# A change to a kernel

A Trainium2 kernel in Tile for eight cores. Each change is traced through the code before it is run; then its result is given, and at the end why.

## The reference

~~~python
import jax, jax.numpy as jnp
from jax import lax
import numpy as np
D_MODEL = 2048
BATCH = 1
SEQ = 256
DEPTH = 2
D_CONV = D_MODEL // 2
CONV_WIDTH = 31
D_POOL = D_MODEL // 2
POOL_WINDOWS = (2, 4, 8, 16)
POOL_GROUP = D_POOL // len(POOL_WINDOWS)
D_SHORT = D_MODEL
SHORT_WIDTH = 3
D_FF = -(-8 * D_MODEL // (3 * 256)) * 256
N_EVEN = (DEPTH + 1) // 2
N_ODD = DEPTH // 2
EPS = 1e-6
kernel_name = 'hybrid_conformer_pool_shortconv_block'
def rms_norm(x, g):
    xf = x.astype(jnp.float32)
    y = xf * lax.rsqrt(jnp.mean(xf * xf, axis=-1, keepdims=True) + EPS)
    return (y * g.astype(jnp.float32)).astype(x.dtype)
def layer_norm(x, g, b):
    xf = x.astype(jnp.float32)
    mu = jnp.mean(xf, axis=-1, keepdims=True)
    xc = xf - mu
    var = jnp.mean(xc * xc, axis=-1, keepdims=True)
    y = xc * lax.rsqrt(var + EPS) * g.astype(jnp.float32) + b.astype(jnp.float32)
    return y.astype(x.dtype)
def causal_depthwise_conv(x, w):
    k, c = w.shape
    return lax.conv_general_dilated(
        x, w[:, None, :].astype(x.dtype), window_strides=(1,),
        padding=[(k - 1, 0)], dimension_numbers=('NWC', 'WIO', 'NWC'),
        feature_group_count=c)
def multiscale_pool(v, w_pool, scale):
    b, s, _ = v.shape
    vf = v.astype(jnp.float32)
    cnt_pos = jnp.arange(s) + 1
    outs = []
    for g, w in enumerate(POOL_WINDOWS):
        xg = vf[..., g * POOL_GROUP:(g + 1) * POOL_GROUP]
        cs = jnp.cumsum(xg, axis=1)
        lag = jnp.pad(cs, ((0, 0), (w, 0), (0, 0)))[:, :s]
        cnt = jnp.minimum(cnt_pos, w).astype(jnp.float32)[None, :, None]
        outs.append((cs - lag) / cnt - xg)
    p = jnp.stack(outs, axis=2).astype(v.dtype)
    p = jnp.einsum('bsgc,gcd->bsgd', p, w_pool).reshape(b, s, D_POOL)
    return p * scale
def conv_pool_mixer(x, norm_g, w_in, conv_w, conv_b, ln_g, ln_b, w_pool, pool_scale, w_out):
    h = rms_norm(x, norm_g)
    u = h @ w_in
    a_val = u[..., :D_CONV]
    a_gate = u[..., D_CONV:2 * D_CONV]
    b_in = u[..., 2 * D_CONV:]
    a = a_val * jax.nn.sigmoid(a_gate)
    a = causal_depthwise_conv(a, conv_w) + conv_b
    a = jax.nn.silu(layer_norm(a, ln_g, ln_b))
    p = multiscale_pool(b_in, w_pool, pool_scale)
    return jnp.concatenate([a, p], axis=-1) @ w_out
def short_conv_mixer(x, norm_g, w_in, conv_w, w_out):
    h = rms_norm(x, norm_g)
    u = h @ w_in
    gate_b = u[..., :D_SHORT]
    gate_c = u[..., D_SHORT:2 * D_SHORT]
    v = u[..., 2 * D_SHORT:]
    y = gate_b * causal_depthwise_conv(gate_c * v, conv_w)
    return y @ w_out
def swiglu(h, w_gate, w_up, w_down):
    return (jax.nn.silu(h @ w_gate) * (h @ w_up)) @ w_down
def _normal(k, shape, fan_in):
    return jax.random.normal(k, shape, jnp.float32) * (fan_in ** -0.5)
def setup_float32(seed: int = 0) -> dict:
    key = jax.random.key(0)
    ks = jax.random.split(key, 20)
    d = D_MODEL
    x = jax.random.normal(ks[0], (BATCH, SEQ, d), jnp.float32)
    mix_norm_e = 1.0 + 0.02 * jax.random.normal(ks[1], (N_EVEN, d), jnp.float32)
    w_in_e = _normal(ks[2], (N_EVEN, d, 2 * D_CONV + D_POOL), d)
    conv_w_e = _normal(ks[3], (N_EVEN, CONV_WIDTH, D_CONV), CONV_WIDTH)
    conv_b_e = 0.02 * jax.random.normal(ks[4], (N_EVEN, D_CONV), jnp.float32)
    ln_g_e = 1.0 + 0.02 * jax.random.normal(ks[5], (N_EVEN, D_CONV), jnp.float32)
    ln_b_e = 0.02 * jax.random.normal(ks[6], (N_EVEN, D_CONV), jnp.float32)
    w_pool_e = _normal(ks[7], (N_EVEN, len(POOL_WINDOWS), POOL_GROUP, POOL_GROUP), POOL_GROUP)
    pool_scale_e = 1.0 + 0.02 * jax.random.normal(ks[8], (N_EVEN, D_POOL), jnp.float32)
    w_out_e = _normal(ks[9], (N_EVEN, D_CONV + D_POOL, d), D_CONV + D_POOL)
    mix_norm_o = 1.0 + 0.02 * jax.random.normal(ks[10], (N_ODD, d), jnp.float32)
    w_in_o = _normal(ks[11], (N_ODD, d, 3 * D_SHORT), d)
    conv_w_o = _normal(ks[12], (N_ODD, SHORT_WIDTH, D_SHORT), SHORT_WIDTH)
    w_out_o = _normal(ks[13], (N_ODD, D_SHORT, d), D_SHORT)
    ffn_norm = 1.0 + 0.02 * jax.random.normal(ks[14], (DEPTH, d), jnp.float32)
    w_gate = _normal(ks[15], (DEPTH, d, D_FF), d)
    w_up = _normal(ks[16], (DEPTH, d, D_FF), d)
    w_down = _normal(ks[17], (DEPTH, D_FF, d), D_FF)
    final_norm = 1.0 + 0.02 * jax.random.normal(ks[18], (d,), jnp.float32)
    return {'x': x, 'mix_norm_e': mix_norm_e, 'w_in_e': w_in_e, 'conv_w_e': conv_w_e,
            'conv_b_e': conv_b_e, 'ln_g_e': ln_g_e, 'ln_b_e': ln_b_e, 'w_pool_e': w_pool_e,
            'pool_scale_e': pool_scale_e, 'w_out_e': w_out_e, 'mix_norm_o': mix_norm_o,
            'w_in_o': w_in_o, 'conv_w_o': conv_w_o, 'w_out_o': w_out_o, 'ffn_norm': ffn_norm,
            'w_gate': w_gate, 'w_up': w_up, 'w_down': w_down, 'final_norm': final_norm}
def reference_float32(x, mix_norm_e, w_in_e, conv_w_e, conv_b_e, ln_g_e, ln_b_e, w_pool_e,
              pool_scale_e, w_out_e, mix_norm_o, w_in_o, conv_w_o, w_out_o, ffn_norm,
              w_gate, w_up, w_down, final_norm):
    h = x
    for i in range(DEPTH):
        j = i // 2
        if i % 2 == 0:
            h = h + conv_pool_mixer(h, mix_norm_e[j], w_in_e[j], conv_w_e[j], conv_b_e[j],
                                    ln_g_e[j], ln_b_e[j], w_pool_e[j], pool_scale_e[j],
                                    w_out_e[j])
        else:
            h = h + short_conv_mixer(h, mix_norm_o[j], w_in_o[j], conv_w_o[j], w_out_o[j])
        h = h + swiglu(rms_norm(h, ffn_norm[i]), w_gate[i], w_up[i], w_down[i])
    return rms_norm(h, final_norm)
_drawn_inputs = setup_float32
def setup_float32(seed=0):
    import zlib
    import numpy as np
    out = dict(_drawn_inputs(seed))
    spreads = {}
    factors = {'mix_norm_e': 2.921,
     'ln_g_e': 19.951,
     'ln_b_e': 21.259,
     'pool_scale_e': 4.055,
     'mix_norm_o': 2.696,
     'ffn_norm': 2.831,
     'final_norm': 8.082,
     'conv_b_e': 4.981}
    for name, (base, spread) in spreads.items():
        noise = np.random.default_rng([zlib.crc32(name.encode()), seed]).standard_normal(out[name].shape)
        drawn = base * np.exp(spread * noise) if base else spread * noise
        out[name] = __import__('jax').numpy.asarray(drawn.astype(out[name].dtype))
    for name, factor in factors.items():
        out[name] = (out[name] * factor).astype(out[name].dtype)
    return out
def setup_inputs():
    return {k: jnp.asarray(v).astype(jnp.bfloat16) for k, v in setup_float32(0).items()}
def reference(**inputs):
    out = reference_float32(**{k: v.astype(jnp.float32) for k, v in inputs.items()})
    return jax.tree.map(lambda v: v.astype(jnp.bfloat16), out)
~~~

## The kernel

This version passes the check below. Parts that the changes do not touch are left out, as marked.

~~~python
import numpy as np
import concourse.bass as bass
from concourse import mybir
BF = mybir.dt.bfloat16
F32 = mybir.dt.float32
ALU = mybir.AluOpType
ACT = mybir.ActivationFunctionType
S8 = ("core_a", "core_b", "hbm")
T = 128
EPS = 1e-6
def input_shard_spec():
    return {
        "conv_w_e": (None, None, S8),
# ... lines 14 to 19 stand in the diff
        "w_out_o": (None, None, S8),
        "ffn_norm": (None, S8),
        "w_gate": (None, None, S8),
        "w_up": (None, None, S8),
        "w_down": (None, None, S8),
        "final_norm": (S8,),
# ... lines 26 to 36 left out
def kernel(tc, ins, outs):
# ... lines 38 to 43 left out
    pid = nc.sync.partition_id()
# ... lines 45 to 54 left out
    def wload(o, i, after=None):
# ... lines 56 to 77 left out
    with (
        tc.sbuf_pool(name="keep", bufs=1) as keep,
        tc.sbuf_pool(name="tmp", bufs=2) as tmp,
        tc.psum_pool(name="psA", bufs=4) as psA,
        tc.psum_pool(name="psB", bufs=2) as psB,
        tc.psum_pool(name="psC", bufs=2) as psC,
    ):
# ... lines 85 to 88 left out
        epst = keep.tile([128, 1], F32, name="epst")
        spinw = keep.tile([128, 128], BF, name="spinw")
        warm = keep.tile([128, 1], F32, name="warm")
        vec1 = keep.tile([128, 16], F32, name="vec1")
# ... lines 93 to 99 stand in the diff
        h = [keep.tile([128, 2, T], F32, name=f"h{s}") for s in range(2)]
        hg = [keep.tile([128, 2, T], F32, name=f"hg{s}") for s in range(2)]
        htok = [hg[s][:].rearrange("p j t -> p (j t)") for s in range(2)]
        statr = [keep.tile([8, 2 * T], F32, name=f"statr{s}") for s in range(2)]
        pr = [keep.tile([128, 8, T], BF, name=f"pr{s}") for s in range(2)]
        ar = [keep.tile([128, 8, T], BF, name=f"ar{s}") for s in range(2)]
        hr = [[keep.tile([128, 8, 2 * T], BF, name=f"hr0_{s}") for s in range(2)],
              [keep.tile([128, 8, 2 * T + 2], BF, name=f"hr1_{s}") for s in range(2)]]
        hr.append(hr[0])
        sr = [[keep.tile([8, 2 * T], BF, name=f"sr{l}_{s}") for s in range(2)] for l in range(3)]
        fsr = [keep.tile([128, 8, 2], F32, name=f"fsr{s}") for s in range(2)]
        g0r = [keep.tile([128, 8, 3 * T], BF, name=f"g0r{s}") for s in range(2)]
        g1r = [keep.tile([128, 8, 2 * T], BF, name=f"g1r{s}") for s in range(2)]
        ghr = [keep.tile([128, 4, T], BF, name=f"ghr{s}") for s in range(2)]
        yr = [[pr[s], ar[s]] for s in range(2)]
        fr = hr[1]
        shared = [*statr, *pr, *ar, *hr[0], *hr[1], *sr[0], *sr[1], *sr[2], *g0r, *g1r, *ghr, *fsr]
        gu0 = keep.tile([128, 16, 2, 384], BF, name="gu0")
        gu1 = keep.tile([128, 16, 2, 320], BF, name="gu1")
        wd = keep.tile([128, 8, 5, 256], BF, name="wd")
        wdh = keep.tile([128, 4, 256], BF, name="wdh")
        wo_e = keep.tile([128, 16, 256], BF, name="wo_e")
# ... lines 122 to 125 left out
        ) as cc, tc.manual_schedule(engines={mybir.EngineType.PE, mybir.EngineType.Pool, mybir.EngineType.DVE, mybir.EngineType.Activation}):
            held = {}
            def bcast(dst, src, pattern, hold=None, flush=True, **kw):
                key = hold if hold is not None else "one"
# ... lines 130 to 133 left out
                g[1] += cc.remote_dma_broadcast_einops(dst, src, remote_sem=g[0], repeat=pattern, **kw)
                g[2].append(dst)
                if flush:
                    cc.wait_inc(g[0], g[1], acquire=g[2])
# ... lines 138 to 154 stand in the diff
                    return win[:, bass.ds(pid * 128 + base, 128)].rearrange("(k p) c -> p k c", p=128)
                sc, gp = nc.scalar, nc.gpsimd
                for q in range(2):
                    wload(xt[0][:, 1024 * q:1024 * q + 1024], x2[0:128, 1024 * q:1024 * q + 1024])
                sc.dma_start(out=ident[:], in_=ident_d[:])
                sc.dma_start(out=vrow1[:], in_=ins["mix_norm_e"][0].rearrange("(a b) -> a b", b=128))
                sc.dma_start(out=vrowa[:], in_=ins["conv_w_e"][0])
                nc.vector.memset(spinw[:], 0.0)
                nc.vector.memset(epst[:], EPS)
                nc.vector.memset(warm[:], 0.0)
                sc.activation(warm[:], warm[:], ACT.Sigmoid)
# ... lines 166 to 196 stand in the diff
                    for k0, k1 in chunks:
                        ks = slice(k0, k1)
                        wload(gu1[:, ks, 0, :], g_[:, ks, 384:704], after)
                        wload(gu1[:, ks, 1, :], u_[:, ks, 384:704], after)
                def load_d(l, after=None):
                    d_ = ins["w_down"][l]
                    for r in range(8):
                        wload(wd[:, r, :, :], d_[704 * r:704 * r + 640, :].rearrange("(t p) c -> p t c", p=128), after)
                    dh = d_.rearrange("(r q) c -> r q c", q=704)[:, 640:704, :]
                    for a in range(4):
                        wload(wdh[:, a, :], dh[:, 16 * a:16 * a + 16, :], after)
                load_g0(0)
                load_g1(0, CHUNKS)
                load_d(0)
                nc.sync.dma_start(out=identf[:], in_=identf_d[:])
                nc.sync.dma_start(out=gfin[:], in_=ins["final_norm"][:].partition_broadcast(128))
# ... lines 213 to 215 left out
                wps = psC.tile([128, 128], F32, name="wps", tag="C")
                def spin(n):
                    for _ in range(n):
# ... lines 219 to 222 left out
                def xsq(s):
                    junk = xT[s][:].rearrange("p k t -> p (k t)")
                    ssq = ssqs[s] = tmp.tile([128, 2], F32, name="ssq")
                    nc.vector.scalar_tensor_tensor(junk[:, 0:1024], xt[s][:, 0:1024], 1.0, xt[s][:, 0:1024], op0=ALU.mult, op1=ALU.mult, accum_out=ssq[:, 0:1])
                    nc.scalar.activation(junk[:, 1024:2048], xt[s][:, 1024:2048], ACT.Square, accum_out=ssq[:, 1:2])
                def xrstd(s):
                    rst = tmp.tile([128, 1], F32, name="rst")
                    nc.vector.tensor_tensor(rst[:], ssqs[s][:, 0:1], ssqs[s][:, 1:2], op=ALU.add)
                    nc.vector.tensor_scalar(rst[:], rst[:], 1.0 / 2048, EPS, op0=ALU.mult, op1=ALU.add)
                    rsq = tmp.tile([128, 1], F32, name="rsq")
# ... lines 233 to 240 stand in the diff
                            nc.tensor.matmul(px[:, i, :], xt[s][:, 128 * k:128 * k + 128], dg[s][:], start=True, stop=True)
                        if k4 in on_dve:
                            g4 = vec1[:, 4 * k4:4 * k4 + 4].unsqueeze(2).to_broadcast([128, 4, T])
                            nc.vector.tensor_tensor(xT[s][:, 4 * k4:4 * k4 + 4, :], px[:], g4, op=ALU.mult)
                        else:
# ... lines 246 to 253 stand in the diff
                            eng.mul(diag[:, k, :], ident[:], veca[:, k:k + 1])
                        else:
                            eng.tensor_scalar(diag[:, k, :], ident[:], veca[:, k:k + 1], None, op0=ALU.mult)
                def xown():
                    pxo = psC.tile([128, 2, 2, T], BF, name="pxo", tag="C")
                    for s in range(2):
                        for j in range(2):
                            nc.tensor.transpose(pxo[:, s, j, :], xo[:, s, 128 * j:128 * j + 128], ident[:])
                    for s in range(2):
                        nc.scalar.copy(h[s][:], pxo[:, s])
                def xgain():
# ... lines 265 to 273 stand in the diff
                    return sg
                def val(s):
                    pv = psB.tile([128, T], F32, name="pv", tag="B")
                    for k in range(16):
                        nc.tensor.matmul(pv[:], wv[:, k, :], xT[s][:, k, :], start=k == 0, stop=k == 15)
                    return pv
                def glu(s, pv, sg):
                    nc.vector.tensor_tensor(aext[:, 30 + T * s:30 + T * s + T], pv[:], sg[:], op=ALU.mult)
                ac = [early.tile([128, T], F32, name=f"ac{s}") for s in range(2)]
                st = [early.tile([128, 2 * T], BF, name=f"st{s}") for s in range(2)]
                lnv = [{} for s in range(2)]
                def conv(s):
                    pc = psC.tile([128, T], F32, name="pc", tag="C")
                    for k in range(31):
                        nc.tensor.matmul(pc[:], diag[:, k, :], aext[:, T * s + k:T * s + k + T], start=k == 0, stop=k == 30)
                    nc.scalar.activation(st[s][:, 0:T], pc[:], ACT.Identity, bias=vec[:, 0:1])
                    nc.scalar.activation(st[s][:, T:2 * T], pc[:], ACT.Square, bias=vec[:, 0:1])
                    nc.vector.tensor_scalar(ac[s][:], pc[:], vec[:, 0:1], None, op0=ALU.add)
                def stats(s):
                    pst = psC.tile([128, 2 * T], F32, name="pst", tag="C")
                    for i in range(2):
                        nc.tensor.matmul(pst[:, T * i:T * i + T], ones[:], st[s][:, T * i:T * i + T], start=True, stop=True)
# ... lines 296 to 312 stand in the diff
                    nc.tensor.matmul(ps[:], ones8s[:], statr[s][:], start=True, stop=True)
                    return ps
                def ln_a(s, ps, m2=None):
                    if m2 is None:
                        m2 = tmp.tile([128, T], F32, name="m2")
                        nc.scalar.activation(m2[:], ps[:, 0:T], ACT.Square)
                    xc = tmp.tile([128, T], F32, name="xc")
                    nc.vector.tensor_tensor(xc[:], ac[s][:], ps[:, 0:T], op=ALU.subtract)
                    va = tmp.tile([128, T], F32, name="va")
                    nc.vector.tensor_tensor(va[:], ps[:, T:2 * T], m2[:], op=ALU.subtract)
                    nc.vector.tensor_scalar(va[:], va[:], 0.0, EPS, op0=ALU.max, op1=ALU.add)
                    sd = tmp.tile([128, T], F32, name="sd")
                    rsqrt(tmp, sd[:], va[:], [128, T])
                    return xc, sd
                def ln_b(s, xc, sd, mid=None):
                    nc.vector.tensor_tensor(xc[:], xc[:], sd[:], op=ALU.mult)
                    sg = tmp.tile([128, T], F32, name="sg2")
                    nc.scalar.activation(sg[:], xc[:], ACT.Sigmoid, scale=vec[:, 1:2], bias=vec[:, 2:3])
                    y = tmp.tile([128, T], F32, name="y")
                    nc.vector.tensor_scalar(y[:], xc[:], vec[:, 1:2], vec[:, 2:3], op0=ALU.mult, op1=ALU.add)
                    if mid is not None:
                        mid()
# ... lines 335 to 351 stand in the diff
                nc.scalar.copy(vec1[:], vps1[:])
                vpsa = psC.tile([128, 31], BF, name="vpsa", tag="C")
                nc.tensor.transpose(vpsa[:], vrowa[:], ident[0:31, 0:31])
                nc.scalar.copy(veca[:], vpsa[:])
                spin(14)
# ... lines 357 to 363 stand in the diff
                pv0 = val(0)
# ... lines 365 to 392 stand in the diff
                GC = (0, 4, 2)
                sent = [None]
                def resid(s, po, l):
                    hb = tmp.tile([128, 2, T], BF, name="hb")
                    for j in range(2):
                        sent[0] = nc.vector.scalar_tensor_tensor(hb[:, j, :], po[:, j, :], gv[:, GC[l] + j:GC[l] + j + 1], hg[s][:, j, :], op0=ALU.mult, op1=ALU.add)
                    bcast(hr[l][s][:, :, 0:2 * T], hb[:].rearrange("p j t -> p (j t)"), "R p f -> S p R f")
                    nc.vector.tensor_tensor(h[s][:], h[s][:], po[:], op=ALU.add)
                    hq = tmp.tile([128, 2, T], BF, name="hq", tag="hq")
                    nc.scalar.activation(hq[:], h[s][:], ACT.Square)
                    def send():
                        pss = psC.tile([128, T], F32, name="pss", tag="C")
                        for j in range(2):
                            nc.tensor.matmul(pss[:], ones[:], hq[:, j, :], start=j == 0, stop=j == 1)
                        srow = tmp.tile([1, 2 * T], BF, name="srow2")
                        nc.vector.tensor_copy(srow[:, 0:T], pss[0:1, :])
                        nc.vector.tensor_tensor(srow[:, T:2 * T], pss[0:1, :], srow[:, 0:T], op=ALU.subtract)
                        bcast(sr[l][s][:], srow[:], "R p f -> S (R p) f")
                        if l < 2:
                            for j in range(2):
                                nc.vector.tensor_scalar(hg[s][:, j, :], h[s][:, j, :], gv[:, GC[l + 1] + j:GC[l + 1] + j + 1], None, op0=ALU.mult)
                    return send
                def rnorm(l, s):
                    pr_ = psC.tile([128, T], F32, name="prn", tag="C")
                    for i in range(2):
                        nc.tensor.matmul(pr_[:], ones[0:8, :], sr[l][s][:, T * i:T * i + T], start=i == 0, stop=i == 1)
                    R = tmp.tile([128, T], F32, name="R")
                    vs = tmp.tile([128, T], F32, name="vs")
                    nc.vector.tensor_scalar(vs[:], pr_[:], 2048 * EPS, None, op0=ALU.add)
                    rsqrt(tmp, R[:], vs[:], [128, T])
                    return R
                def hk(l, s, k):
                    return hr[l][s][:, k // 2, T * (k % 2):T * (k % 2) + T]
                def bc3(R, n):
                    return R[:].unsqueeze(1).to_broadcast([128, n, T])
                def gu_group0(l, s, mid):
                    pg = psA.tile([128, 3, T], F32, name="pg0", tag="A")
                    pu = psA.tile([128, 3, T], F32, name="pu0", tag="A")
                    for q, (k0, k1) in enumerate(CHUNKS):
                        for i, ps in enumerate((pg, pu)):
                            for m in range(3):
                                for k in range(k0, k1):
                                    nc.tensor.matmul(ps[:, m, :], gu0[:, k, i, 128 * m:128 * m + 128], hk(l, s, k), start=k == 0 and m == 0, stop=k == 15 and m == 2)
                        for f in mid.get(q, ()):
                            f()
                    R = Rs[s]
                    gr = tmp.tile([128, 3, T], BF, name="gr")
                    nc.vector.tensor_tensor(gr[:], pg[:], bc3(R, 3), op=ALU.mult)
                    nc.scalar.activation(gr[:], gr[:], ACT.Silu)
                    ur = tmp.tile([128, 3, T], BF, name="ur")
                    nc.vector.tensor_tensor(ur[:], pu[:], bc3(R, 3), op=ALU.mult)
                    nc.vector.tensor_tensor(ur[:], ur[:], gr[:], op=ALU.mult)
                    bcast(g0r[s][:], ur[:].rearrange("p m t -> p (m t)"), "R p f -> S p R f", hold=s, flush=False)
                def gu_group1(l, s, R, mid=()):
# ... lines 447 to 456 left out
                    for k in range(16):
                        for i in range(2):
                            nc.tensor.matmul(pg[64 * i:64 * i + 64, 2, :], gu1[:, k, i, 256:320], hk(l, s, k), start=False, stop=k == 15)
                    ur = tmp.tile([128, 2, T], BF, name="ur1")
                    nc.vector.tensor_tensor(ur[:], pu[:], bc3(R, 2), op=ALU.mult)
                    gr = tmp.tile([128, 3, T], BF, name="gr1")
                    gh = tmp.tile([64, T], BF, name="gh")
                    uh = tmp.tile([64, T], BF, name="uh")
                    nc.vector.tensor_tensor(gr[:, 0:2, :], pg[:, 0:2, :], bc3(R, 2), op=ALU.mult)
                    nc.scalar.activation(gr[:, 0:2, :], gr[:, 0:2, :], ACT.Silu)
                    nc.vector.tensor_tensor(gh[:], pg[0:64, 2, :], R[0:64, :], op=ALU.mult)
                    nc.scalar.activation(gh[:], gh[:], ACT.Silu)
                    nc.vector.tensor_tensor(uh[:], pg[64:128, 2, :], R[64:128, :], op=ALU.mult)
                    nc.vector.tensor_tensor(ur[:], ur[:], gr[:, 0:2, :], op=ALU.mult)
                    bcast(g1r[s][:], ur[:].rearrange("p m t -> p (m t)"), "R p f -> S p R f", hold=s, flush=False)
                    nc.vector.tensor_tensor(uh[:], uh[:], gh[:], op=ALU.mult)
# ... lines 473 to 513 stand in the diff
                win_o = ins["w_in_o"][0]
                for sec in (1, 2, 0):
                    v_ = win_o[:, bass.ds(pid * 256 + 2048 * sec, 256)].rearrange("(k p) c -> p k c", p=128)
                    for q in range(4):
                        ks = slice(4 * q, 4 * q + 4)
                        wload(wi[:, ks, sec, :], v_[:, ks, :])
# ... lines 520 to 529 stand in the diff
                    ks = ktiles(s)
                    for j in range(2):
                        for i, (w_, a_) in enumerate(ks):
                            nc.tensor.matmul(po[:, j, :], w_[:, 128 * j:128 * j + 128], a_, start=i == 0, stop=i == len(ks) - 1)
                        if j == 0 and snd is not None:
                            snd()
# ... lines 536 to 589 stand in the diff
                    nc.vector.reduce_sum(tot[:], fsr[s][:], axis=mybir.AxisListType.XY)
                    nc.scalar.activation(tot[:], tot[:], ACT.Sqrt, scale=1.0 / 2048, bias=epst[:, 0:1])
                    tr = tmp.tile([128, 1], F32, name="tr")
                    nc.vector.reciprocal(tr[:], tot[:])
                    for q in range(4):
                        rs = slice(2 * q, 2 * q + 2)
                        nc.vector.tensor_scalar(fr[s][:, rs, 0:256], fr[s][:, rs, 0:256], tr[:, 0:1], None, op0=ALU.mult)
# ... lines 597 to 600 left out
                for s in range(2):
                    ks = ktiles(s)
                    fs = tmp.tile([128, 2], F32, name="fs")
                    for c, cs in enumerate((slice(0, 128), slice(128, 256))):
                        w = cs.stop - cs.start
                        pf = psB.tile([128, w], F32, name="pf", tag="B")
# ... lines 607 to 620 left out
~~~

## The check

Each version is built for the chip and then run in the instruction-level simulator with its race detector on. The run must end, and the outputs must be finite and agree with the reference within bounds. A version can fail by a data race, a semaphore race, a deadlock, NaN or inf, wrong values, a read of memory that it has not written, or a refusal by the build. The simulator fills memory that was never written with NaN and refuses most reads of bytes that still belong to an earlier tile. Tile gives a tile its slot at its first write; tiles of one tag take their slots in the order in which the code first writes them, while other ready work may be reordered; a deadlock over slots is found when the kernel is built.

## Change 1, to the kernel above

~~~diff
--- before.py
+++ after.py
@@ -14,6 +14,8 @@
         "conv_b_e": (None, S8),
         "ln_g_e": (None, S8),
         "ln_b_e": (None, S8),
+        "w_pool_e": (None, ("core_a", "core_b"), None, "hbm"),
+        "pool_scale_e": (None, S8),
         "w_out_e": (None, None, S8),
         "mix_norm_o": (None, S8),
         "conv_w_o": (None, None, S8),
@@ -93,7 +95,7 @@
         vrow1 = keep.tile([16, 128], BF, name="vrow1")
         veca = keep.tile([128, 31], F32, name="veca")
         vrowa = keep.tile([31, 128], BF, name="vrowa")
-        NV = 23
+        NV = 16
         vrow = keep.tile([NV, 128], BF, name="vrow")
         vec = keep.tile([128, NV], F32, name="vec")
         gfin = keep.tile([128, 256], BF, name="gfin")
@@ -138,17 +140,16 @@
                     del held[key]
             with tc.sbuf_pool(name="early", bufs=1) as early:
                 xt = [early.tile([128, 2048], BF, name=f"xt{s}") for s in range(2)]
-                xo = early.tile([128, 2, 256], BF, name="xo")
+                xo = wd[:, 7, 0:2, :]
                 xT = [early.tile([128, 16, T], BF, name=f"xT{s}") for s in range(2)]
                 diag = early.tile([128, 31, 128], BF, name="diag")
                 wv = early.tile([128, 16, 128], BF, name="wv")
                 wg = early.tile([128, 16, 128], BF, name="wg")
-                wb = early.tile([128, 16, 128], BF, name="wb")
-                wp = early.tile([128, 4, 2, 256], BF, name="wp")
+                wb = early.tile([128, 16, 256], BF, name="wb")
+                wp = early.tile([128, 2, 128], BF, name="wp")
                 band = early.tile([128, 2, 256], BF, name="band")
                 aext = early.tile([128, 30 + 256], BF, name="aext")
-                bt = [early.tile([128, 128], BF, name=f"bt{s}") for s in range(2)]
-                p2 = [xT[s][:, 0:8, :] for s in range(2)]
+                bt = [early.tile([128, 256], BF, name=f"bt{s}") for s in range(2)]
                 x2 = ins["x"][0]
                 win = ins["w_in_e"][0]
                 def winsec(base):
@@ -166,31 +167,31 @@
                 gp.dma_start(out=vrow[0:1, :], in_=ins["conv_b_e"][:])
                 gp.dma_start(out=vrow[1:2, :], in_=ins["ln_g_e"][:])
                 gp.dma_start(out=vrow[2:3, :], in_=ins["ln_b_e"][:])
-                gp.dma_start(out=vrow[3:11, :], in_=ins["pool_scale_e"][0].rearrange("(a b) -> a b", b=128))
-                gp.dma_start(out=vrow[11:15, :], in_=ins["ffn_norm"].rearrange("l (a b) -> (l a) b", b=128))
-                gp.dma_start(out=vrow[15:17, :], in_=ins["mix_norm_o"][0].rearrange("(a b) -> a b", b=128))
-                gp.dma_start(out=vrow[17:23, :], in_=ins["conv_w_o"][0].rearrange("k (a b) -> (k a) b", b=128))
+                gp.dma_start(out=vrow[3:4, :], in_=ins["pool_scale_e"][:])
+                gp.dma_start(out=vrow[4:8, :], in_=ins["ffn_norm"].rearrange("l (a b) -> (l a) b", b=128))
+                gp.dma_start(out=vrow[8:10, :], in_=ins["mix_norm_o"][0].rearrange("(a b) -> a b", b=128))
+                gp.dma_start(out=vrow[10:16, :], in_=ins["conv_w_o"][0].rearrange("k (a b) -> (k a) b", b=128))
                 wload(wg[:], winsec(1024))
                 wload(wv[:], winsec(0))
                 wload(xt[1][:], x2[128:256, :])
-                wload(wb[:], winsec(2048))
+                wb_d = win[:, bass.ds((pid // 2) * 256 + 2048, 256)].rearrange("(k p) c -> p k c", p=128)
+                for k0 in (0, 8):
+                    wload(wb[:, k0:k0 + 8, :], wb_d[:, k0:k0 + 8, :])
                 wload(band[:], bands[bass.ds(pid, 1)].rearrange("o p s t -> (o p) s t"))
-                wload(xo[:], x2[:, bass.ds(pid * 256, 256)].rearrange("(s p) c -> p s c", p=128))
-                wpv = ins["w_pool_e"][0].rearrange("g (i p) c -> p g i c", p=128)
-                for g0 in range(0, 4, 2):
-                    wload(wp[:, g0:g0 + 2], wpv[:, g0:g0 + 2])
+                wload(wp[:], ins["w_pool_e"][0, 0].rearrange("(i p) c -> p i c", p=128))
+                wload(xo, x2[:, bass.ds(pid * 256, 256)].rearrange("(s p) c -> p s c", p=128))
                 window[0] = 704 << 10
                 woe = ins["w_out_e"][0].rearrange("(k p) c -> p k c", p=128)
                 for k0 in (8, 12, 0, 4):
                     wload(wo_e[:, k0:k0 + 4, :], woe[:, k0:k0 + 4, :])
                 CHUNKS = ((0, 4), (4, 7), (7, 10), (10, 13), (13, 16))
-                def load_g0(l):
+                def load_g0(l, chunks=CHUNKS, after=None):
                     g_ = ins["w_gate"][l].rearrange("(k p) c -> p k c", p=128)
                     u_ = ins["w_up"][l].rearrange("(k p) c -> p k c", p=128)
-                    for k0, k1 in CHUNKS:
+                    for k0, k1 in chunks:
                         ks = slice(k0, k1)
-                        wload(gu0[:, ks, 0, :], g_[:, ks, 0:384])
-                        wload(gu0[:, ks, 1, :], u_[:, ks, 0:384])
+                        wload(gu0[:, ks, 0, :], g_[:, ks, 0:384], after)
+                        wload(gu0[:, ks, 1, :], u_[:, ks, 0:384], after)
                 def load_g1(l, chunks, after=None):
                     g_ = ins["w_gate"][l].rearrange("(k p) c -> p k c", p=128)
                     u_ = ins["w_up"][l].rearrange("(k p) c -> p k c", p=128)
@@ -233,8 +234,8 @@
                     rsqrt(tmp, rsq[:], rst[:], [128, 1])
                     dg[s] = tmp.tile([128, 128], BF, name="dg")
                     nc.vector.tensor_scalar(dg[s][:], ident[:], rsq[:, 0:1], None, op0=ALU.mult)
-                def xtrans(s, on_dve, hook=None):
-                    for k4 in range(4):
+                def xtrans(s, banks, on_dve):
+                    for k4 in banks:
                         px = psA.tile([128, 4, T], F32, name="px", tag="A")
                         for i in range(4):
                             k = 4 * k4 + i
@@ -246,8 +247,6 @@
                             for i in range(4):
                                 k = 4 * k4 + i
                                 nc.scalar.mul(xT[s][:, k, :], px[:, i, :], vec1[:, k:k + 1])
-                        if hook is not None and k4 == 2:
-                            hook()
                 def diags(ks, eng):
                     for k in ks:
                         if eng is nc.scalar:
@@ -265,9 +264,11 @@
                     for s in range(2):
                         for j in range(2):
                             nc.vector.tensor_scalar(hg[s][:, j, :], h[s][:, j, :], gv[:, j:j + 1], None, op0=ALU.mult)
-                def gate(s):
+                def gate(s, mid=None):
                     pg = psB.tile([128, T], F32, name="pg", tag="B")
                     for k in range(16):
+                        if k == 8 and mid is not None:
+                            mid()
                         nc.tensor.matmul(pg[:], wg[:, k, :], xT[s][:, k, :], start=k == 0, stop=k == 15)
                     sg = tmp.tile([128, T], F32, name="sg")
                     nc.scalar.activation(sg[:], pg[:], ACT.Sigmoid)
@@ -296,17 +297,27 @@
                     srow = tmp.tile([1, 2 * T], F32, name="srow")
                     nc.scalar.copy(srow[:], pst[0:1, :])
                     bcast(statr[s][:], srow[:], "R p f -> S (R p) f")
-                def b_proj(s):
-                    pb = psB.tile([128, 128], F32, name="pb", tag="B")
+                def b_proj(s, mid=None):
+                    pb = psB.tile([128, 256], F32, name="pb", tag="B")
                     for k in range(16):
+                        if k == 8 and mid is not None:
+                            mid()
                         nc.tensor.matmul(pb[:], xT[s][:, k, :], wb[:, k, :], start=k == 0, stop=k == 15)
                     nc.scalar.copy(bt[s][:], pb[:])
-                def pool(s):
-                    pp = psC.tile([128, T], F32, name="pp", tag="C")
-                    for s2 in range(s + 1):
-                        nc.tensor.matmul(pp[:], bt[s2][:], band[:, s2, T * s:T * s + T], start=s2 == 0, stop=s2 == s)
+                def pool_a(s):
+                    pp = psC.tile([128, 2, T], F32, name="pp", tag="C")
+                    for i in range(2):
+                        for s2 in range(s + 1):
+                            nc.tensor.matmul(pp[:, i, :], bt[s2][:, 128 * i:128 * i + 128], band[:, s2, T * s:T * s + T], start=s2 == 0, stop=s2 == s)
+                    pl = tmp.tile([128, 2, T], BF, name="pl")
+                    nc.scalar.copy(pl[:], pp[:])
+                    return pl
+                def pool_b(s, pl):
+                    pq = psC.tile([128, T], F32, name="pq", tag="C")
+                    for i in range(2):
+                        nc.tensor.matmul(pq[:], wp[:, i, :], pl[:, i, :], start=i == 0, stop=i == 1)
                     po = tmp.tile([128, T], BF, name="po")
-                    nc.scalar.copy(po[:], pp[:])
+                    nc.scalar.mul(po[:], pq[:], vec[:, 3:4])
                     bcast(pr[s][:], po[:], "R p f -> S p R f")
                 def ln_m(s):
                     ps = psC.tile([128, 2 * T], F32, name="pls", tag="C")
@@ -335,17 +346,6 @@
                     ao = tmp.tile([128, T], BF, name="ao")
                     nc.vector.tensor_tensor(ao[:], y[:], sg[:], op=ALU.mult)
                     bcast(ar[s][:], ao[:], "R p f -> S p R f")
-                def pool2(s, ps_pool, tag):
-                    for gp_ in range(2):
-                        pq = ps_pool.tile([128, 4, T], F32, name="pq", tag=tag)
-                        for gi in range(2):
-                            g = 2 * gp_ + gi
-                            for m in range(2):
-                                for i in range(2):
-                                    nc.tensor.matmul(pq[:, 2 * gi + m, :], wp[:, g, i, 128 * m:128 * m + 128], pr[s][:, 2 * g + i, :], start=i == 0, stop=i == 1)
-                        for q in range(4):
-                            c = 4 * gp_ + q
-                            nc.scalar.mul(p2[s][:, c, :], pq[:, q, :], vec[:, 3 + c:4 + c])
                 xsq(0)
                 vps1 = psC.tile([128, 16], BF, name="vps1", tag="C")
                 nc.tensor.transpose(vps1[:], vrow1[:], ident[0:16, 0:16])
@@ -357,7 +357,7 @@
                 xrstd(0)
                 diags(range(0, 31, 3), nc.gpsimd)
                 diags(range(1, 31, 3), nc.scalar)
-                xtrans(0, (0, 2, 3))
+                xtrans(0, range(4), (0, 2, 3))
                 diags((2, 11, 20, 29), nc.scalar)
                 diags((5, 8, 14, 17, 23, 26), nc.vector)
                 sg0 = gate(0)
@@ -365,28 +365,28 @@
                 glu(0, pv0, sg0)
                 vps = psC.tile([128, NV], BF, name="vps", tag="C")
                 nc.tensor.transpose(vps[:], vrow[:], ident[0:NV, 0:NV])
+                xsq(1)
                 nc.vector.tensor_copy(vec[:], vps[:])
                 sq2048 = float(np.sqrt(2048.0))
                 gv = keep.tile([128, 6], F32, name="gv")
-                nc.vector.tensor_scalar(gv[:], vec[:, 11:17], sq2048, None, op0=ALU.mult)
-                xsq(1)
                 xrstd(1)
                 conv(0)
+                nc.vector.tensor_scalar(gv[:], vec[:, 4:10], sq2048, None, op0=ALU.mult)
                 stats(0)
-                held_ps = []
+                xtrans(1, (0, 1, 2), (0, 1))
+                lnst = []
                 def pls0():
                     ps = ln_m(0)
                     m2 = tmp.tile([128, T], F32, name="m2")
                     nc.scalar.activation(m2[:], ps[:, 0:T], ACT.Square)
-                    held_ps.extend((ps, m2))
-                xtrans(1, (0, 1), pls0)
-                ln0 = ln_a(0, *held_ps)
-                b_proj(0)
-                sg1 = gate(1)
-                pool(0)
+                    xtrans(1, (3,), ())
+                    lnst.extend(ln_a(0, ps, m2))
+                b_proj(0, pls0)
+                pl0 = pool_a(0)
+                sg1 = gate(1, lambda: pool_b(0, pl0))
                 pv1 = val(1)
-                ln_b(0, *ln0, lambda: glu(1, pv1, sg1))
-                pool2(0, psA, "A")
+                ln_b(0, *lnst)
+                glu(1, pv1, sg1)
                 xown()
                 conv(1)
                 xgain()
@@ -473,41 +473,42 @@
                     bcast(ghr[s][:], uh[:], "R (a b) f -> S (R b) a f", sizes={"a": 4, "b": 16}, hold=s, flush=True)
                 def ktiles(s):
                     ks = [(wd[:, r, t, :], g0r[s][:, r, T * t:T * t + T]) for r in range(8) for t in range(3)]
+                    ks += [(wd[:, r, 3 + t, :], g1r[s][:, r, T * t:T * t + T]) for r in range(8) for t in range(2)]
                     ks += [(wdh[:, a, :], ghr[s][:, a, :]) for a in range(4)]
-                    ks += [(wd[:, r, 3 + t, :], g1r[s][:, r, T * t:T * t + T]) for r in range(8) for t in range(2)]
                     return ks
                 Rs = [None, None]
                 def mkR(l, s):
                     def f():
                         Rs[s] = rnorm(l, s)
                     return f
-                def ffn_up(l, snd):
-                    gu_group0(l, 0, {0: [snd], 1: [mkR(l, 0)]})
+                def ffn_up(l, mid):
+                    gu_group0(l, 0, mid)
+                    gu_group0(l, 1, {1: [mkR(l, 1)]})
                     gu_group1(l, 0, Rs[0])
-                    gu_group0(l, 1, {1: [mkR(l, 1)]})
                     gu_group1(l, 1, Rs[1])
                 pos = [psA.tile([128, 2, T], F32, name=f"poe{s}", tag="A") for s in range(2)]
                 def wout_e(s, part):
                     for j in range(2):
                         for k in range(8):
                             if part == 0:
-                                nc.tensor.matmul(pos[s][:, j, :], wo_e[:, 8 + k, 128 * j:128 * j + 128], p2[s][:, k, :], start=k == 0 and j == 0, stop=False)
+                                nc.tensor.matmul(pos[s][:, j, :], wo_e[:, 8 + k, 128 * j:128 * j + 128], pr[s][:, k, :], start=k == 0 and j == 0, stop=False)
                             else:
                                 nc.tensor.matmul(pos[s][:, j, :], wo_e[:, k, 128 * j:128 * j + 128], ar[s][:, k, :], start=False, stop=k == 7 and j == 1)
                 wout_e(0, 0)
                 stats(1)
                 wout_e(0, 1)
                 snd0 = resid(0, pos[0], 0)
-                b_proj(1)
-                pool(1)
-                snd0()
-                ln1 = ln_a(1, ln_m(1))
+                b_proj(1, snd0)
+                pl1 = pool_a(1)
+                ps1 = ln_m(1)
+                pool_b(1, pl1)
+                ln1 = ln_a(1, ps1)
                 ln_b(1, *ln1)
                 snd1 = []
                 def last():
                     wout_e(1, 1)
                     snd1.append(resid(1, pos[1], 0))
-                gu_group0(0, 0, {1: [lambda: pool2(1, psB, "B")], 2: [mkR(0, 0)], 3: [lambda: wout_e(1, 0), last]})
+                gu_group0(0, 0, {1: [mkR(0, 0)], 2: [lambda: wout_e(1, 0)], 3: [last], 4: [lambda: snd1[0]()]})
             with tc.sbuf_pool(name="late", bufs=1, reuse_waits="tile") as late:
                 wi = late.tile([128, 16, 3, 256], BF, name="wi")
                 wo_o = late.tile([128, 16, 256], BF, name="wo_o")
@@ -520,10 +521,10 @@
                 woo = ins["w_out_o"][0].rearrange("(k p) c -> p k c", p=128)
                 for q in range(4):
                     wload(wo_o[:, 4 * q:4 * q + 4, :], woo[:, 4 * q:4 * q + 4, :])
-                gu_group1(0, 0, Rs[0], snd1)
                 gu_group0(0, 1, {1: [mkR(0, 1)]})
+                gu_group1(0, 0, Rs[0])
                 gu_group1(0, 1, Rs[1])
-                load_g0(1)
+                load_g0(1, CHUNKS[:3])
                 snd = None
                 for s in range(2):
                     po = psB.tile([128, 2, T], F32, name="pod", tag="B")
@@ -536,54 +537,65 @@
                     snd = resid(s, po, 1)
                 cv = late.tile([128, 2, 2 + 256], F32, name="cv")
                 nc.vector.memset(cv[:, :, 0:2], 0.0)
+                def sec(s, n, js, ps, at=0):
+                    for j in js:
+                        for k in range(16):
+                            nc.tensor.matmul(ps[:, j - at, :], wi[:, k, n, 128 * j:128 * j + 128], hk(1, s, k), start=k == 0, stop=k == 15)
+                def conv_o(s, j, pv_, cr, R):
+                    o0 = 2 + T * s
+                    nc.vector.tensor_tensor(cv[:, j, o0:o0 + T], pv_[:, 0, :], cr[:, j, :], op=ALU.mult)
+                    cy = tmp.tile([128, T], F32, name="cy")
+                    nc.scalar.mul(cy[:], cv[:, j, o0 - 2:o0 - 2 + T], vec[:, 10 + j:11 + j])
+                    for tap in (1, 2):
+                        w_ = vec[:, 10 + 2 * tap + j:11 + 2 * tap + j]
+                        nc.vector.scalar_tensor_tensor(cy[:], cv[:, j, o0 - 2 + tap:o0 - 2 + tap + T], w_, cy[:], op0=ALU.mult, op1=ALU.add)
+                    nc.vector.tensor_tensor(cy[:], cy[:], R[:], op=ALU.mult)
+                    return cy
+                def wout_o(s, mid=None):
+                    po = psB.tile([128, 2, T], F32, name="poo", tag="B")
+                    for j in range(2):
+                        for k in range(16):
+                            nc.tensor.matmul(po[:, j, :], wo_o[:, k, 128 * j:128 * j + 128], yr[s][k % 2][:, k // 2, :], start=k == 0, stop=k == 15)
+                    return resid(s, po, 2)
+                snd_o = [None, None]
+                sent_y = [None]
                 for s in range(2):
                     pcc = psA.tile([128, 2, T], F32, name="pcc", tag="A")
-                    pvv = psA.tile([128, 2, T], F32, name="pvv", tag="A")
-                    pbb = psA.tile([128, 2, T], F32, name="pbb", tag="A")
-                    for sec, ps in ((1, pcc), (2, pvv), (0, pbb)):
-                        for j in range(2):
-                            for k in range(16):
-                                nc.tensor.matmul(ps[:, j, :], wi[:, k, sec, 128 * j:128 * j + 128], hk(1, s, k), start=k == 0, stop=k == 15)
-                            if sec == 1 and j == 0:
-                                R = rnorm(1, s)
-                            if sec == 1 and j == 1 and s == 0:
-                                snd()
+                    pv_ = [psA.tile([128, 1, T], F32, name="pvv", tag="A") for _ in range(2)]
+                    sec(s, 1, (0,), pcc)
+                    R = rnorm(1, s)
+                    sec(s, 1, (1,), pcc)
                     R2 = tmp.tile([128, T], F32, name="R2")
                     nc.vector.tensor_tensor(R2[:], R[:], R[:], op=ALU.mult)
                     cr = tmp.tile([128, 2, T], F32, name="cr", tag="cr")
                     nc.vector.tensor_tensor(cr[:], pcc[:], bc3(R2, 2), op=ALU.mult)
-                    o0 = 2 + T * s
-                    nc.vector.tensor_tensor(cv[:, :, o0:o0 + T], pvv[:], cr[:], op=ALU.mult)
-                    cy = tmp.tile([128, 2, T], F32, name="cy")
-                    for j in range(2):
-                        nc.scalar.mul(cy[:, j, :], cv[:, j, o0 - 2:o0 - 2 + T], vec[:, 17 + j:18 + j])
-                    for tap in (1, 2):
-                        for j in range(2):
-                            w_ = vec[:, 17 + 2 * tap + j:18 + 2 * tap + j]
-                            nc.vector.scalar_tensor_tensor(cy[:, j, :], cv[:, j, o0 - 2 + tap:o0 - 2 + tap + T], w_, cy[:, j, :], op0=ALU.mult, op1=ALU.add)
-                    nc.vector.tensor_tensor(cy[:], cy[:], bc3(R, 2), op=ALU.mult)
+                    sec(s, 2, (0,), pv_[0], 0)
+                    cy = [conv_o(s, 0, pv_[0], cr, R), None]
+                    if s == 0:
+                        snd()
+                    else:
+                        snd_o[0] = wout_o(0)
+                    sec(s, 2, (1,), pv_[1], 1)
+                    cy[1] = conv_o(s, 1, pv_[1], cr, R)
+                    pbb = psA.tile([128, 2, T], F32, name="pbb", tag="A")
                     yb = tmp.tile([128, 2, T], BF, name="yb")
                     for j in range(2):
-                        nc.vector.tensor_tensor(yb[:, j, :], pbb[:, j, :], cy[:, j, :], op=ALU.mult)
+                        sec(s, 0, (j,), pbb)
+                    for j in range(2):
+                        sent_y[0] = nc.vector.tensor_tensor(yb[:, j, :], pbb[:, j, :], cy[j][:], op=ALU.mult)
                         bcast(yr[s][j][:], yb[:, j, :], "R p f -> S p R f", hold="y", flush=j == 1)
-                snd = None
-                for s in range(2):
-                    po = psB.tile([128, 2, T], F32, name="poo", tag="B")
-                    for j in range(2):
-                        for k in range(16):
-                            nc.tensor.matmul(po[:, j, :], wo_o[:, k, 128 * j:128 * j + 128], yr[s][k % 2][:, k // 2, :], start=k == 0, stop=k == 15)
-                        if j == 0 and snd is not None:
-                            snd()
-                    snd = resid(s, po, 2)
                 def totok(s):
                     pt = psC.tile([128, 256], F32, name="pt", tag="C")
                     for j in range(2):
                         nc.tensor.transpose(pt[:, 128 * j:128 * j + 128], h[s][:, j, :], identf[:])
                     nc.scalar.copy(htok[s], pt[:])
                 totok(0)
-                load_g1(1, CHUNKS, sent[0])
-                load_d(1, sent[0])
-                ffn_up(2, lambda: (snd(), totok(1)))
+                load_g0(1, CHUNKS[3:], sent_y[0])
+                load_g1(1, CHUNKS)
+                load_d(1)
+                def wout_1():
+                    snd_o[1] = wout_o(1)
+                ffn_up(2, {0: [snd_o[0]], 1: [wout_1], 2: [mkR(2, 0)], 3: [lambda: (snd_o[1](), totok(1))]})
                 nc.scalar.activation(warm[:], warm[:], ACT.Sqrt)
                 def finish(s, engs):
                     tot = tmp.tile([128, 1], F32, name="tot")
~~~

### Trace

1. The diff in order.
- Shard spec: `w_pool_e` becomes a [1,1,256,128] piece and `pool_scale_e` a [1,128] piece.
- `NV` 23→16: `vrow`, `vec`.
- `xo` stops being its own tile and becomes `wd[:, 7, 0:2, :]`; `wb` widens to 256 columns, `wp` shrinks to [128,2,128], `bt` widens, `p2` goes.
- Loads: `vrow` rows renumbered, `wb` in two halves, `wp`, then `xo`.
- `load_g0` gains `chunks`, `after`.
- `xtrans` takes `banks`; `gate` and `b_proj` take `mid`; `pool` splits into `pool_a`/`pool_b` (tag C); `pool2` goes.
- Early call order; `wout_e` part 0 reads `pr`.
- `ktiles` and `ffn_up` reordered; snd/mkR hooks moved.
- Late: `sec`, `conv_o`, `wout_o`; tag A tiles `pcc`, `pvv` twice, `pbb`; weight loads of layer 1 split.

2. Vector indices. Rows are now 0..2 conv_b, ln_g, ln_b; 3 pool scale; 4..7 ffn; 8..9 mix; 10..15 conv taps. `gv` takes `vec[:, 4:10]`, six columns, as `vec[:, 11:17]` did, so `GC = (0, 4, 2)` still fits. Taps use 10+2*tap+j: 10, 11, 12..15, the last being 15 of 16. These agree.

3. Pool mathematics. Does the 256-column `wb` belong to the right group? Core pid loads columns `(pid // 2) * 256 + 2048`, group pid//2; `w_pool_e[0, 0]` is that group with 128 output columns chosen by `hbm`. Output channel is 256*(pid//2)+128*(pid%2) = 128*pid, which lands in slot pid of `pr`. `pool_a` for s=0 makes two [128,128] blocks from `bt[0]`; s=1 sums s2=0,1. `pool_b` contracts i=0,1, then multiplies by `vec[:, 3:4]`. Part 0 of `wout_e` reads `pr[s][:, k, :]` with `wo_e` row block 8+k. That is the reference's order of pool, project, scale; the arithmetic holds.

4. Space. Per partition: `wb` +4096, `wp` −3584, `bt` +512, `xo` −1024: net 0. `pl` adds 2×512 and `cy` loses 2×512. Growth is nil.

5. Slots in the early part. Tag C: pc, pst, pls, pp, pq over two slots. pq takes the slot of pls, whose readers are the Square on ACT and two DVE operations of `ln_a`, all traced inside `pls0`, before `pool_b`. No later instruction has to run first. Tag A: four px for s=0, then banks 0,1,2 and 3 for s=1, each evacuated by an instruction traced beside it. Tag A after that: poe0, pg0, pu0, poe1 in first-write order, four slots. Tag B: pb, pg, pv1; `pv1` is read by `glu(1, ...)` before pb of `b_proj(1)`, which in any case takes the slot of the gate. For s=1, pss, pp1, ps1, pq1: pq1 takes pp1's slot, freed by the copy into `pl`. No cycle appears.

6. `mid` inside open accumulations. At k=8 of `b_proj(0)` PE runs `ln_m(0)` (tag C) and px (tag A); pb is in tag B. Different tiles lie in different banks, and the Trainium skill's PSUM page limits `first_mm` clearing to the written bank, so pb's partial sum survives.

7. `xo`. Who writes its bytes before the first read? The chain, in trace order:
 - `wload(xo, x2[:, bass.ds(pid * 256, 256)]...)` writes `wd[:, 7, 0:2, :]`.
 - The unchanged calls `load_g0(0)`, `load_g1(0, CHUNKS)`, `load_d(0)` follow, at the head of the program.
 - In `load_d`, r runs 0..7: r=0 writes `wd[:, 0, :, :]` from rows 0..639; r=3 rows 2112..2751; r=7 writes `wd[:, 7, :, :]` from rows 4928..5567. That last write covers t=0..4, so t=0 and t=1 of slot 7, which are all of `xo`.
 - `xown()` is called only after `glu(1, pv1, sg1)`, far below. It transposes `xo[:, s, 128 * j:128 * j + 128]` into `pxo` and copies into `h[s]`.

8. Can the reads still get x? Tile derives dependencies from the order of tracing, through one tile `wd`. The load for r=7 must follow the `xo` load (write after write), and the transposes in `xown` must follow the load for r=7 (read after write). So the program is fully ordered, with no race, but what is read is w_down rows 4928+128*s+p, columns of this core's shard. No second load of `xo` stands between. The body of `wload` is left out, but its call for `load_d(0)` has `after=None`, and `xown` is not yet defined at that point, so no earlier read could be recorded. The original `xo` was a private tile in `early`, where this could not occur.

9. Consequence. `h[s]` holds w_down values, whose spread is about 5632^-0.5 ≈ 0.013, where x has spread 1. `xgain` carries them to `hg`; `resid` computes `h + po`, and the residual stream lacks x altogether. Mixing still uses the correct `xt`, so numbers stay finite, but x's contribution to the residual is gone and the final norm does not restore it.

10. Remaining places. `ffn_up(2, ...)`: `snd_o[0]` is set in the s=1 trip through `wout_o(0)`; `wout_1` sets `snd_o[1]` at q=1, used at q=3; `mkR(2, 0)` follows the send at q=0. `snd1[0]` is filled by `last` at q=3 and called at q=4, and five chunks exist. Tag A per late trip: pcc, pvv, pvv, pbb, four slots, each evacuated in its trip; `cy` needs two slots and has two. `hg[0]` for `wout_o(0)` was written by the s=0 send, called in the s=1 trip of the down projection. `load_g0(1, CHUNKS[:3])` and `CHUNKS[3:]` together cover all chunks. Hold keys 0 and 1 separate the interleaved gu groups. Nothing fails here.

11. Weighing. The one fault found is certain on every schedule, because dependency tracking enforces the overwritten value. No build refusal or cycle was found ahead of it, and the wrong bytes are initialised, finite weights of the tile being read. The forecast is finite outputs that miss the reference.

Verdict before the run: it gives wrong values (chance of passing: 4 in 100).

### Result

The version gave wrong values.

~~~text
AssertionError: relative error 1.379832e-01 > 2e-2
assert 0.13798322738656324 < 0.02
~~~

## Trying a fix

Steps 7 to 9 found it: `load_d(0)` at r=7 overwrites `xo` in `wd[:, 7, 0:2, :]` before `xown()` reads it. The residual stream then lacks x, which accounts for the message's relative error 0.13798322738656324 against the bound 2e-2.

~~~diff
--- before.py
+++ after.py
@@ -200,7 +200,7 @@
                         wload(gu1[:, ks, 0, :], g_[:, ks, 384:704], after)
                         wload(gu1[:, ks, 1, :], u_[:, ks, 384:704], after)
-                def load_d(l, after=None):
+                def load_d(l, after=None, rs=range(8)):
                     d_ = ins["w_down"][l]
-                    for r in range(8):
+                    for r in rs:
                         wload(wd[:, r, :, :], d_[704 * r:704 * r + 640, :].rearrange("(t p) c -> p t c", p=128), after)
                     dh = d_.rearrange("(r q) c -> r q c", q=704)[:, 640:704, :]
@@ -209,5 +209,5 @@
                 load_g0(0)
                 load_g1(0, CHUNKS)
-                load_d(0)
+                load_d(0, None, range(7))
                 nc.sync.dma_start(out=identf[:], in_=identf_d[:])
                 nc.sync.dma_start(out=gfin[:], in_=ins["final_norm"][:].partition_broadcast(128))
@@ -389,4 +389,5 @@
                 glu(1, pv1, sg1)
                 xown()
+                wload(wd[:, 7, :, :], ins["w_down"][0][4928:5568, :].rearrange("(t p) c -> p t c", p=128), None)
                 conv(1)
                 xgain()
~~~

`xo` now keeps x until the four transposes have read it; the slot-7 weights are loaded afterwards and before the first down projection. Rows 4928 to 5567 fill all five blocks, and `load_d(1)` keeps its eight loads. No space is added. The left-out body of `wload` likely only paces loads, so the delayed one should create no cycle. A second numerical fault hidden by the first remains possible but was not found. Chance of passing: 88 in 100.

The patched version passed the check.

The run confirms that loading slot 7 after `xown()` cures the fault and that its remaining weights still arrive correctly; it was not run on a chip. The slot-7 load gives up its early place and waits for the transposes. The forecast guessed that the left-out body of `wload` only paces loads; the pass shows no cycle, not what the body does. A private `early` tile would also do if its 1024 bytes per partition fit.

## Why change 1 failed

The deciding rule comes from the language: Tile tracks read and write hazards in trace order. A late read is thus ordered behind the last earlier writer of its bytes, even where that is the wrong one. This gives no race, and here no NaN either, because the bytes hold finite weights.

Before the change `xo` was a tile of its own in `early`, so no weight load touched its bytes before `xown()` read them. A chip would hold the same wrong residual, since the order is enforced by the program itself.

The trace in hindsight. Steps 7 and 8 decided it and hold: they found the printed write over the bytes of `xo` between its load and its read in `xown`, and showed that dependency tracking fixes the order. Step 8 met the left-out body of `wload` and closed it with `after=None` and the late definition of `xown`, both printed. The patched version keeps `xo` in `wd` and moves only the slot-7 load, so its pass also settles the doubts about pool arithmetic, slots, vector rows and the hooks in steps 2 to 6 and 10, as far as the check goes. Step 9 gave no size for the error; the run gives about 0.138. Its remark that mixing still uses the correct `xt` is too wide: that holds for the first mixer alone, since both feed-forward parts and the short convolution read the residual stream that lacks x.

To carry over. When a change moves a buffer into a view of another tile, list the later writes to that tile in trace order up to the view's last read, and check that none of them covers bytes of the view that are still to be read. Tile puts such an overwrite in traced order and reports nothing.
